# A change to a kernel

A Trainium2 kernel in raw Bass. Each change is traced through the code before it is run; then its result is given, and at the end why.

## The inputs

From the reference program:

~~~python
D_MODEL = 1024
BATCH = 1
SEQ = 256
DEPTH = 1
GRID_W = 64
CTX_LEN = 256
N_MIXERS = 2
CONV_WIDTH = 3
GLA_HEADS = 4
GLA_DK_TOT = D_MODEL // 2
GLA_DV_TOT = D_MODEL
GLA_DK = GLA_DK_TOT // GLA_HEADS
GLA_DV = GLA_DV_TOT // GLA_HEADS
GLA_GATE_RANK = 16
GLA_TAU = 16.0
GLA_CHUNK = 64
D_FF = -(-8 * D_MODEL // (3 * 256)) * 256
N_ADA = 6
EPS = 1e-6
DEPTH_2 = 2
D_FF_2 = 2816
N_NORMS = 6
HEAD_DIM = 64
CONV_CH = 512
CONV_K = 31
SWA_HQ = 8
SWA_HKV = 2
SWA_G = SWA_HQ // SWA_HKV
WINDOW = 128
BLK = 128
FOX_H = 16
AB_IN = 2 * CONV_CH + SWA_HQ * HEAD_DIM + 2 * SWA_HKV * HEAD_DIM
AB_OUT = CONV_CH + SWA_HQ * HEAD_DIM
FOX_IN = 3 * FOX_H * HEAD_DIM + FOX_H
FOX_OUT = FOX_H * HEAD_DIM
NEG = -1e30
_drawn_inputs = setup_inputs
def setup_inputs(seed=0):
    out = dict(first_inputs(seed))
    for name, value in second_inputs(seed + 1).items():
        if name != "x":
            out[name + "_2"] = value
    return out
def setup_inputs(seed=0):
    import zlib
    import numpy as np
    out = dict(_drawn_inputs(seed))
    spreads = {}
    factors = {'norm1_g': 3.016, 'norm2_g': 6.493, 'conv_ln_b_2': 2.976}
    for name, (base, spread) in spreads.items():
        noise = np.random.default_rng([zlib.crc32(name.encode()), seed]).standard_normal(out[name].shape)
        drawn = base * np.exp(spread * noise) if base else spread * noise
        out[name] = __import__('jax').numpy.asarray(drawn.astype(out[name].dtype))
    for name, factor in factors.items():
        out[name] = (out[name] * factor).astype(out[name].dtype)
    return out
~~~

## The kernel

This version passes the check below. Parts that the changes do not touch are left out, as marked.

~~~python
from contextlib import ExitStack
import concourse.bass as bass
from concourse import mybir
ALU = mybir.AluOpType
ACT = mybir.ActivationFunctionType
F32 = mybir.dt.float32
F32R = mybir.dt.float32r
AX_X = mybir.AxisListType.X
P = 128
SEQ = 256
TOKT = SEQ // P
D = 1024
KT = D // P
EPS = 1e-6
NEG = -1e30
SLOT = 2048
NSLOT = 3
# ... lines 18 to 32 left out
FOX_H = 16
GRID_W = 64
CONV, FFN0, FFN1, AB, FFN2, FFN3, FOX, FFN4 = range(8)
UNITS = {CONV: 16, AB: 11, FOX: 16}
BASE = {}
_n = ADA_FIRST
for _s in range(8):
    BASE[_s] = _n
    _n += UNITS.get(_s, FFN_UNITS)
TOTAL = _n
C_CONVW, C_CB, C_LNG, C_LNB, C_PRE = 0, 24, 28, 32, 36
C_G1 = C_PRE + 4 * 8
C_BF = C_G1 + 8
N_PAR = C_BF + 1
# ... lines 47 to 50 left out
NORMED = (CONV, FFN0, AB, FOX)
FOLDED = (FFN1, FFN2, FFN3, FFN4)
FFNS = (FFN0,) + FOLDED
def x_count(b, t, h):
    return 4 * b + 2 * t + h + 1
def xn_count(s, t):
    return 2 * NORMED.index(s) + t + 1
def x_event(s):
    return s if s < 2 else s + 1
FINAL_EVENT = 2
# ... lines 61 to 67 stand in the diff
        o = n - BASE[s]
        if 0 <= o < FFN_UNITS - 1 and (o < 2 or o % 3 != 1):
            second = o == 1 or (o > 1 and o % 3 == 0)
            return C_PRE + 8 * i + (4 if second else 0)
    return None
def block_program(nc, out, **w):
    x_d = w["x"].rearrange("b (t p) d -> p (b t) d", p=P)
# ... lines 75 to 82 left out
    def ffn_weights(s):
        if s == FFN0:
# ... lines 85 to 87 left out
        layer, half = {FFN1: (0, 0), FFN2: (0, 1), FFN3: (1, 0), FFN4: (1, 1)}[s]
# ... lines 89 to 95 left out
    with ExitStack() as ctx:
# ... lines 97 to 100 left out
        ps = ctx.enter_context(nc.psum_tensor("ps", [P, 8, 512], F32))
        raw = sb("raw", [P, NSLOT, SLOT])
        w_hi = sb("w_hi", [P, NSLOT, SLOT], F32R)
        w_lo = sb("w_lo", [P, NSLOT, SLOT], F32R)
        x = sb("x_sb", [P, TOKT, D])
        tmp = sb("tmp", [P, TOKT, D])
        xn = sb("xn", [P, TOKT, D])
        xT_hi = sb("xT_hi", [P, KT, SEQ], F32R)
        xT_lo = sb("xT_lo", [P, KT, SEQ], F32R)
# ... lines 110 to 116 left out
        rows = sb("rows", [P, 4, D])
        ident = sb("ident", [P, P])
# ... lines 119 to 121 left out
        par = sb("par", [P, N_PAR])
# ... lines 123 to 184 left out
        hi_ready = sem("hi_ready")
        hi_piece = sem("hi_piece")
        raw_done = sem("raw_done")
        w_used = sem("w_used")
# ... lines 189 to 213 left out
        y_tok0 = sem("y_tok0")
        y_sq = sem("y_sq")
        y_std = sem("y_std")
        y_rstd = sem("y_rstd")
# ... lines 218 to 221 left out
        t_done = sem("t_done")
# ... lines 223 to 226 left out
        xT_hi_ok = sem("xT_hi_ok")
        xT_ok = sem("xT_ok")
        rows_landed = sem("rows_landed")
        out_landed = sem("out_landed")
        up_tok0 = sem("up_tok0")
# ... lines 232 to 277 left out
        d_raw_v = sem("d_raw_v")
        d_ok = sem("d_ok")
        def slot_of(n):
            return n % NSLOT
        def weight_count(n):
            return n - ADA_FIRST + 1
        def y_unit(b):
# ... lines 285 to 290 stand in the diff
        EVAC_AB = 10
        def ffn_index(s):
            return (FFN0, FFN1, FFN2, FFN3, FFN4).index(s)
        block = ctx.enter_context(nc.Block())
        @block.sync
        def _(sp):
            def load(n, j, dst_src):
# ... lines 298 to 300 left out
                for dst, src in dst_src:
                    sp.dma_start(dst, src).then_inc(landed[slot_of(n)], 16)
            def columns(n, wd, k0, c0, width, kts=4):
                dst = raw[:, slot_of(n), 0:kts * width].rearrange("p (k c) -> p k c", k=kts)
                h = kts // 2
                return [(dst[:, i:i + h, :], wd[:, k0 + i:k0 + i + h, c0:c0 + width]) for i in (0, h)]
            def pair_rows(n, wd, k):
                dst = raw[:, slot_of(n), :].rearrange("p (k c) -> p k c", k=2)
                return [(dst[:, i:i + 1, :], wd[:, bass.ds(k + i, 1), :]) for i in range(2)]
            def up_unit(n, gate, up, k0, c0):
                dst = raw[:, slot_of(n), :].rearrange("p (k h c) -> p k h c", k=4, h=2)
                return [(dst[:, :, i, :], wd[:, k0:k0 + 4, bass.ds(c0, FCH)]) for i, wd in enumerate((gate, up))]
            def load_rows(s):
# ... lines 314 to 318 left out
                sp.dma_start(rows[:, 1, :], post).then_inc(rows_landed, 16)
                if s + 1 in NORMED:
                    sp.dma_start(rows[:, 0, :], norm_row(*PRE_ROW[s + 1])).then_inc(rows_landed, 16)
# ... lines 322 to 350 left out
            sp.dma_start(rows[:, 0, :], w["norm2_g"].to_broadcast([P, D])).then_inc(g2_row_landed, 16)
# ... lines 352 to 397 left out
            for t in range(TOKT):
                for h in range(2):
                    sp.wait_ge(x_new, x_count(FFN4, t, h))
                    c = slice(h * 512, (h + 1) * 512)
# ... lines 402 to 404 left out
        def _(pe):
            def product(o, a_hi, a_lo, b_hi, b_lo, first, last):
                pe.matmul(o, a_hi, b_lo, start=first, stop=False, skip_group_check=True)
                pe.matmul(o, a_hi, b_hi, start=False, stop=False, skip_group_check=True)
                return pe.matmul(o, a_lo, b_hi, start=False, stop=last, skip_group_check=True)
            def unit(n, j=0):
                pe.wait_ge(raw_done, n + 1 + NSLOT * j)
                return w_hi[:, slot_of(n), :], w_lo[:, slot_of(n), :]
            def tok(t):
                return slice(t * P, (t + 1) * P)
            def turn_x(s, t):
                if s in NORMED:
                    pe.wait_ge(xn_done, xn_count(s, t))
# ... lines 418 to 429 stand in the diff
                    c = slice(k * 512, (k + 1) * 512)
                    mm = product(ps[:, t, :], xT_hi[:, k0 + k, tok(t)], xT_lo[:, k0 + k, tok(t)], hi[:, c], lo[:, c],
                                 k0 + k == 0, k0 + k == KT - 1)
                return mm
            def turn_hid(s, j):
                for f in range(2):
                    for t in range(TOKT):
                        tr = pe.transpose(ps[:, 2, f * SEQ + t * P:f * SEQ + (t + 1) * P], hid[:, t, tok(f)], ident[:, :])
                tr.then_inc(hT_ps, 1)
            def down_part(n, aT_hi, aT_lo, k0, t, first, last, j=0, ks=(0, 1)):
                hi, lo = unit(n, j)
                for k in ks:
                    for h in range(2):
                        c = slice(k * D + h * 512, k * D + (h + 1) * 512)
                        mm = product(ps[:, 4 + 2 * t + h, :], aT_hi[:, k0 + k, tok(t)], aT_lo[:, k0 + k, tok(t)],
                                     hi[:, c], lo[:, c], first and k == 0, last and k == 1)
                return mm
# ... lines 447 to 462 stand in the diff
                    pe.wait_ge(hid_done, 2 * NCH * f + 1 + 2 * j_hid)
                    up_part(n_a, 0, 0, j)
                    pe.wait_ge(hid_done, 2 * NCH * f + 2 + 2 * j_hid)
                    up_part(n_a, 0, 1, j).then_inc(w_used, 1)
                    turn_hid(s, j_hid)
                    up_part(n_a + 1, 4, 0, j).then_inc(up_tok0, 1)
                    up_part(n_a + 1, 4, 1, j).then_inc(w_used, 1)
                    pe.wait_ge(hT_ok, NCH * f + j_hid + 1)
                    down_part(n_a + 2, hT_hi, hT_lo, 0, 0, first, False, j)
                    down_part(n_a + 2, hT_hi, hT_lo, 0, 1, first, False, j).then_inc(w_used, 1)
# ... lines 473 to 476 left out
                if s == FFN0:
# ... lines 478 to 480 left out
                up_part(last - 3, 0, 0)
                pe.wait_ge(hid_done, 2 * (NCH * f + NCH - 1))
                up_part(last - 3, 0, 1).then_inc(w_used, 1)
                turn_hid(s, NCH - 2)
                up_part(last - 2, 4, 0).then_inc(up_tok0, 1)
                up_part(last - 2, 4, 1).then_inc(w_used, 1)
                if s == FFN0:
                    pe.wait_ge(ada_row_a, 3)
                    gate_row(1)
                pe.wait_ge(hT_ok, NCH * (f + 1) - 1)
                down_part(last - 1, hT_hi, hT_lo, 0, 0, False, False, ks=(0,))
                pe.wait_ge(hid_done, 2 * NCH * (f + 1))
                turn_hid(s, NCH - 1)
                down_part(last - 1, hT_hi, hT_lo, 0, 0, False, False, ks=(1,))
                down_part(last - 1, hT_hi, hT_lo, 0, 1, False, False).then_inc(w_used, 1)
# ... lines 496 to 503 stand in the diff
                    for k in range(4):
                        if ready and k % 2 == 0:
                            pe.wait_ge(xT_ok, 2 * u + k // 2 + 1)
                        for c in range(4):
                            w_k = [v[:, k * 512 + c * P:k * 512 + (c + 1) * P] for v in (hi, lo)]
                            mm = product(ps[:, bank + c // 2, (c % 2) * SEQ:(c % 2 + 1) * SEQ], *w_k,
                                         xT_hi[:, 4 * u + k, :], xT_lo[:, 4 * u + k, :],
                                         u == 0 and k == 0 and c % 2 == 0, u == 1 and k == 3)
                    mm.then_inc(w_used, 1)
            def token_part(n, second, bank, t):
                hi, lo = unit(n)
                for k in range(4):
                    c = slice(k * 512, (k + 1) * 512)
                    kt = 4 * second + k
                    mm = product(ps[:, bank, :], xT_hi[:, kt, tok(t)], xT_lo[:, kt, tok(t)], hi[:, c], lo[:, c],
                                 kt == 0, kt == KT - 1)
                return mm
            def pair_part(n, h, bank):
                hi, lo = unit(n)
                for k in range(4 * h, 4 * h + 4):
                    for c in range(2):
                        w_k = [v[:, k * 256 + c * P:k * 256 + (c + 1) * P] for v in (hi, lo)]
                        mm = product(ps[:, bank, c * SEQ:(c + 1) * SEQ], *w_k, xT_hi[:, k, :], xT_lo[:, k, :],
                                     k == 0 and c == 0, k == KT - 1)
                if h == 1:
                    mm.then_inc(w_used, 1)
            def row_everywhere(banks, acc):
                for h in range(2):
                    mm = pe.matmul(ps[:, banks + h, :], ones[:, :], acc[:, h * 512:(h + 1) * 512], start=True, stop=True)
                mm.then_inc(ada_ps, 1)
# ... lines 534 to 538 left out
            def scores(s, i):
# ... lines 540 to 545 left out
                for g in range(2):
                    r = slice(g * DH, (g + 1) * DH)
                    mm = pe.matmul(ps[:, item_bank(i) + g, P:3 * P], q[r, i, P:SEQ], key(s, i)[r, :], start=True, stop=True)
                mm.then_inc(s_ps, 1)
            def turn_probs(s, i):
                pe.wait_ge(p_done, first_item[s] + i + 1)
                for g in range(2):
                    for b in range(3):
                        tr = pe.transpose(ps[:, item_bank(i) + g, tok(b)], p_of[s][:, i % 2, g, tok(b)], ident[:, :])
                tr.then_inc(pT_psd, 1)
            def head_outputs(s, i):
# ... lines 557 to 559 left out
                for b, o, p in ((0, slice(0, P), slice(0, P)), (0, slice(P, SEQ), slice(P, 2 * P)), (1, slice(P, SEQ), slice(2 * P, 3 * P))):
                    for g in range(2):
                        r = slice(g * DH, (g + 1) * DH)
                        mm = pe.matmul(ps[r, o_bank, o], value(s, i, g, b), pT_of[s][:, i % 2, g, p],
                                       start=b == 0, stop=p.start != P)
                mm.then_inc(o_ps, 1)
            pe.wait_ge(consts, 1)
            pe.wait_ge(c_landed, 16)
            pe.transpose(ps[:, 5, 0:KT], cond_rows[:, :], ident[0:KT, 0:KT]).then_inc(c_ps, 1)
            pe.wait_ge(par_landed, 224)
            pe.transpose(ps[:, 6, 0:N_PAR], par_rows[0:N_PAR, 0, :], ident[0:N_PAR, 0:N_PAR])
            pe.transpose(ps[:, 7, 0:P], par_rows[:, 1, :], ident[:, :]).then_inc(par_ps, 1)
            for t in range(TOKT):
                pe.wait_ge(xn_done, t + 1)
                for k in range(KT):
                    tr = pe.transpose(ps[:, k // 2, (k % 2) * SEQ + t * P:(k % 2) * SEQ + (t + 1) * P], xn[:, t, tok(k)], ident[:, :])
                    if t == 1 and k % 2:
                        tr.then_inc(xT_ps, 1)
            pe.wait_ge(raw_done, ADA_FIRST)
            for h in range(2):
                for part_k in (4 * h, KT + 4 * h):
                    for k in range(part_k, part_k + 4):
                        mm = pe.matmul(ps[:, 4 + h, k:k + 1], ada_sum0[:, k * P:(k + 1) * P], ones[:, 0:1], start=True, stop=True)
                mm.then_inc(mod_ps, 1)
            n = BASE[CONV]
            pe.wait_ge(par_ready, 3)
            for m in range(6):
# ... lines 587 to 591 left out
                if m == 3:
                    pe.wait_ge(ada_v_add, 2 * ADA_CH)
                    row_everywhere(0, tmp[:, 0, :])
            pe.wait_ge(ada_row_a, 1)
            pe.wait_ge(ada_v_add, 4 * ADA_CH)
            row_everywhere(0, tmp[:, 1, :])
            pe.wait_ge(evac_v, 4)
            pe.wait_ge(evac_a, 2)
            for i in range(4):
                pe.wait_ge(yT_ok, i // 2 + 1)
                first, last = i == 0, i == 3
                mm = down_part(n + 12 + i, yT_hi, yT_lo, 2 * i, 0, first, last)
                if last:
                    mm.then_inc(y_tok0, 1)
                down_part(n + 12 + i, yT_hi, yT_lo, 2 * i, 1, first, last).then_inc(w_used, 1)
                if i == 2:
                    pe.wait_ge(ada_p_done, ADA_CH)
                    row_everywhere(2, ada_acc)
            ffn(FFN0)
# ... lines 611 to 626 stand in the diff
            def turn_glu(t):
                pe.wait_ge(evac_v, 5 + t)
                for c in range(CCT):
                    tr = pe.transpose(ps[:, t, tok(c)], sig[:, t, tok(c)], ident[:, :])
                tr.then_inc(glu_ps, 1)
            turn_glu(0)
            token_part(n + 3, 1, 7, 1).then_inc(w_used, 1)
            hi, lo = unit(n + 4)
            for k in range(KT):
                product(ps[:, 2, 0:SEQ], hi[:, k * 256:k * 256 + P], lo[:, k * 256:k * 256 + P], xT_hi[:, k, :], xT_lo[:, k, :],
                        k == 0, k == KT - 1)
            turn_glu(1)
            for t in range(TOKT):
                for k in range(KT):
                    c = slice(k * 256 + P, (k + 1) * 256)
                    mm = product(ps[:, 3, tok(t)], xT_hi[:, k, tok(t)], xT_lo[:, k, tok(t)], hi[:, c], lo[:, c],
                                 k == 0, k == KT - 1)
            mm.then_inc(w_used, 1)
            pair_part(n + 5, 0, 4)
            pair_part(n + 5, 1, 4)
            def long_conv(c):
                for m in range(TAPM):
                    for q in range(4):
                        mm = pe.matmul(ps[32 * q:32 * q + 32, 6 + c // 2, (c % 2) * SEQ:(c % 2 + 1) * SEQ],
                                       tap_w[m // 4][:, m % 4, 4 * c + q, :], rep[:, q, c, m:m + SEQ],
                                       start=m == 0, stop=m == TAPM - 1, skip_group_check=True)
                mm.then_inc(conv_pe, 1)
# ... lines 654 to 674 left out
            for t in range(TOKT):
                for c in range(CCT):
                    tr = pe.transpose(ps[:, 6 + t, tok(c)], acc31[:, c, tok(t)], ident[:, :])
                tr.then_inc(ln_ps, 1)
# ... lines 679 to 683 left out
            for t in range(TOKT):
                for c in range(CCT):
                    tr = pe.transpose(ps[:, 6 + c // 2, (c % 2) * SEQ + t * P:(c % 2) * SEQ + (t + 1) * P],
                                      ln_y[:, t, tok(c)], ident[:, :])
                tr.then_inc(lnT_ps, 1)
# ... lines 689 to 692 left out
            down_part(n + 7, yT_hi, yT_lo, 4, 1, True, False).then_inc(w_used, 1)
            down_part(n + 8, yT_hi, yT_lo, 6, 1, False, False).then_inc(w_used, 1)
            pe.wait_ge(yT_ok, 3)
            down_part(n + 9, yT_hi, yT_lo, 0, 0, False, False)
            down_part(n + 9, yT_hi, yT_lo, 0, 1, False, False).then_inc(w_used, 1)
            down_part(n + 10, yT_hi, yT_lo, 2, 0, False, True).then_inc(y_tok0, 1)
            down_part(n + 10, yT_hi, yT_lo, 2, 1, False, True).then_inc(w_used, 1)
            ffn(FFN2)
            ffn(FFN3)
            n = BASE[FOX]
            def value_part(u, t):
                mm = token_part(n + u, u % 2, 4 + 2 * (u // 2) + t, t)
                if t == 1:
                    mm.then_inc(w_used, 1)
# ... lines 707 to 710 left out
            def distance_rows(quad):
                if quad:
                    pe.wait_ge(d_raw_a, quad)
                    pe.wait_ge(d_raw_v, quad)
                for i in (2 * quad, 2 * quad + 1):
                    for g in range(2):
                        h = 2 * i + g
                        r = slice(32 * (h % 4), 32 * (h % 4) + FOX_H)
                        mm = pe.matmul(ps[:, h % 4, 0:SEQ], ident[r, r.start + h:r.start + h + 1].to_broadcast([FOX_H, P]), cT[r, :],
# ... lines 720 to 733 stand in the diff
                mm = product(ps[:, 0, 0:SEQ], zf_hi[:, k, :], zf_lo[:, k, :], xT_hi[:, k, :], xT_lo[:, k, :], k == 0, k == KT - 1)
            mm.then_inc(zf_p, 1)
            value_part(1, 1)
            value_part(2, 0)
            value_part(2, 1)
            pe.wait_ge(zf_v, 1)
            for t in range(TOKT):
                tr = pe.transpose(ps[:, 0, SEQ + t * FOX_H:SEQ + (t + 1) * FOX_H], cT[0:FOX_H, tok(t)], ident[0:FOX_H, 0:FOX_H])
            tr.then_inc(zf_p, 1)
            value_part(3, 0)
            pe.wait_ge(zf_a, 2)
            distance_rows(0)
            value_part(3, 1)
# ... lines 747 to 753 left out
            def out_part(u, t):
                pe.wait_ge(oT_ok, 4 + 2 * (u - 12) + 2)
                mm = down_part(n + u, yT_hi, yT_lo, 2 * (u - 12), t, u == 12, u == 15)
                if t == 1:
                    mm.then_inc(w_used, 1)
                elif u == 15:
                    mm.then_inc(y_tok0, 1)
# ... lines 761 to 780 left out
        def _(act):
            warmed = [0]
            def warm_up(func):
                c = warmed[0]
                warmed[0] += 1
                act.activation(warm[:, c:c + 1], eps[:, 0:1], func)
            def split(n, j=0, wait_used=True):
                v = weight_count(n) - 1
                if n >= TOTAL:
                    return
                act.wait_ge(landed[slot_of(n)], 32 * (n // NSLOT + 1 + j) if isinstance(j, int) else j * 32 + 32 * (n // NSLOT + 1))
                if not (isinstance(j, int) and v + NSLOT * j < NSLOT):
                    act.wait_ge(w_used, v - NSLOT + 1 + NSLOT * j)
                g = gain_column(n)
                if g is None:
                    act.activation(w_hi[:, slot_of(n), :], raw[:, slot_of(n), :], ACT.Copy).then_inc(hi_ready, 1)
                else:
                    for k in range(4):
                        c = slice(k * 512, (k + 1) * 512)
                        a = act.activation(w_hi[:, slot_of(n), c], raw[:, slot_of(n), c], ACT.Copy, scale=par[:, g + k:g + k + 1])
                    a.then_inc(hi_ready, 1)
            def split_late(n):
                if n >= TOTAL:
# ... lines 804 to 814 stand in the diff
                act.activation(stat[:, 1, c:c + 1], stat[:, 0, c:c + 1], ACT.Sqrt, bias=eps[:, 0:1]).then_inc(std, 1)
            def root_y(b, t):
                act.wait_ge(w_used if t else y_tok0, weight_count(y_unit(b)) if t else b + 1)
                e = 2 * (b - FFN1) + t
                square_root(STAT_Y + e, ps[:, 4 + 2 * t:6 + 2 * t, :].rearrange("p b n -> p (b n)"), xn[:, t, :],
                            y_sq, y_std, e + 1)
            def root_x(e, t):
                square_root(2 * e + t, x[:, t, :], (tmp if e else xn)[:, t, :], x_sq, x_std, 2 * e + t + 1)
            def turned_hi(s, t):
# ... lines 824 to 834 stand in the diff
                def after(t):
                    if b == FFN0:
                        act.wait_ge(x_mid, t + 1)
# ... lines 838 to 845 stand in the diff
                    split(BASE[s] + 2)
                    turned_hi(s, 1)
# ... lines 848 to 853 stand in the diff
                    before(1)
                    split(BASE[s] + 2)
                    turned_hi(s, 1)
                else:
                    after(0)
                    after(1)
                if func is not None:
                    warm_up(func)
            def ffn(s):
                f, n = ffn_index(s), BASE[s]
                v = weight_count(n)
                def gates(j):
                    for t in range(TOKT):
                        if t == 0:
                            act.wait_ge(up_tok0, NCH * f + 1 + j)
                        else:
                            act.wait_ge(w_used, v + 1 if isinstance(j, int) and j == 0 else v + 3 * j)
                        c = 2 * x_event(s) + t
                        act.activation(sil[:, t, :], ps[:, t, 0:FCH], ACT.Silu,
                                       scale=stat[:, 2, c:c + 1] if s in FOLDED else 1.0).then_inc(sil_done, 1)
                def turned(j, dst):
                    act.wait_ge(hT_ps, NCH * f + 1 + j)
                    act.activation(dst, ps[:, 2, :].rearrange("p (f c) -> p f c", f=2), ACT.Copy).then_inc(hT_hi_ok, 1)
# ... lines 877 to 888 left out
                def gate_row(h):
                    act.wait_ge(ada_ps, 4 + h)
                    act.activation(rows[:, 2, h * 512:(h + 1) * 512], ps[:, 3, :], ACT.Copy).then_inc(ada_row_a, 1)
# ... lines 892 to 925 left out
            act.activation(par[:, :], ps[:, 6, 0:N_PAR], ACT.Copy).then_inc(par_ready, 1)
            act.activation(cw31[:, :], ps[:, 7, 0:P], ACT.Copy).then_inc(par_ready, 1)
# ... lines 928 to 932 left out
            for k in range(0, KT, 2):
                act.wait_ge(xnT_ok, k // 2 + 1)
                act.activation(xT_hi[:, k:k + 2, :], xnT[:, k:k + 2, :], ACT.Copy).then_inc(xT_hi_ok, 1)
# ... lines 936 to 938 left out
            for k in range(2, 18):
                m = (k - 4) // 2
                if k % 2 == 0 and 0 <= m < 6:
                    act.wait_ge(w_used, weight_count(n + 2 * m + 1))
                    if m % 3 == 0:
                        if m == 3:
                            act.wait_ge(evac_v, 1)
                        act.activation(gate_c[:, :, :].rearrange("p a b -> p (a b)"),
                                       ps[:, 6:8, :].rearrange("p b n -> p (b n)"), ACT.Copy).then_inc(evac_a, 1)
                    if m % 3 == 2:
                        h = m // 3
                        act.wait_ge(evac_v, 2 * h + 2)
                        act.activation(yT_hi[:, 4 * h:4 * h + 4, :], conv_y[:, :, :], ACT.Copy).then_inc(yT_hi_ok, 1)
# ... lines 952 to 955 left out
                if k == 11:
                    act.wait_ge(ada_ps, 1)
                    act.activation(rows[:, 1, :], ps[:, 0:2, :].rearrange("p b n -> p (b n)"), ACT.Copy).then_inc(ada_row_a, 1)
            act.wait_ge(ada_ps, 3)
            act.activation(rows[:, 3, :], ps[:, 2:4, :].rearrange("p b n -> p (b n)"), ACT.Copy).then_inc(ada_row_a, 1)
# ... lines 961 to 972 left out
            def probs_out(s, i):
                act.wait_ge(pT_psd, first_item[s] + i + 1)
                act.activation(pT_of[s][:, i % 2, 0, :], ps[:, item_bank(i), 0:384], ACT.Copy).then_inc(pT_okA, 1)
            def outputs_hi(s, i):
                act.wait_ge(o_ps, first_item[s] + i + 1)
                act.activation(yT_hi[:, out_kt[s] + i, :], ps[:, item_bank(i), 0:SEQ], ACT.Copy).then_inc(oT_hi_ok, 1)
# ... lines 979 to 984 left out
            def glu_out(t):
                act.wait_ge(glu_ps, t + 1)
                act.activation(glu_y[:, :, t * P:(t + 1) * P],
                               ps[:, t, :].rearrange("p (c n) -> p c n", c=CCT), ACT.Copy).then_inc(evac_a, 1)
            def conv_out(c):
                act.wait_ge(conv_pe, 2 * (c // 2) + 2)
                act.activation(acc31[:, c, :], ps[:, 6 + c // 2, (c % 2) * SEQ:(c % 2 + 1) * SEQ], ACT.Identity,
                               bias=par[:, C_CB + c:C_CB + c + 1]).then_inc(conv_done, 1)
            def queries_out(u):
                act.wait_ge(w_used, weight_count(n + u))
                i = 2 * (u - 5)
                act.activation(q_ab[:, i:i + 2, :], ps[:, u - 1, :].rearrange("p (a c) -> p a c", a=2),
                               ACT.Copy).then_inc(evac_a, 1)
            split(n + 3)
            act.wait_ge(w_used, weight_count(n + 1))
# ... lines 1000 to 1007 left out
            act.wait_ge(w_used, weight_count(n + 4))
            for g in range(SWA_HKV):
                r = slice(g * DH, (g + 1) * DH)
                act.activation(k_ab[r, g, :], ps[r, 2, 0:SEQ], ACT.Copy).then_inc(evac_a, 1)
# ... lines 1012 to 1014 left out
            act.activation(v_ab.rearrange("p a b -> p (a b)"), ps[:, 3, 0:SEQ], ACT.Copy).then_inc(evac_a, 1)
# ... lines 1016 to 1034 left out
            warm_up(ACT.Sqrt)
            for t in range(TOKT):
                act.wait_ge(ln_stat, t + 1)
                act.activation(zf[:, 7, 8 * t + 2:8 * t + 3], zf[:, 7, 8 * t + 1:8 * t + 2], ACT.Sqrt, bias=eps[:, 0:1]).then_inc(ln_std, 1)
            warm_up(ACT.Silu)
            probs_out(AB, 3)
            outputs_hi(AB, 3)
            act.wait_ge(lnT_ps, 2)
            for c in range(CCT):
                a = act.activation(ab_y[:, c, :], ps[:, 6 + c // 2, (c % 2) * SEQ:(c % 2 + 1) * SEQ], ACT.Silu,
                                   scale=par[:, C_LNG + c:C_LNG + c + 1], bias=par[:, C_LNB + c:C_LNB + c + 1])
# ... lines 1046 to 1051 stand in the diff
            between(AB, ACT.Silu)
            ffn(FFN2)
            between(FFN2, ACT.Silu)
            ffn(FFN3)
            between(FFN3, ACT.Exp)
            n = BASE[FOX]
            act.wait_ge(zf_p, 1)
            act.activation(zf_4[:, 0, :], ps[:, 0, 0:SEQ], ACT.Identity, bias=par[:, C_BF:C_BF + 1]).then_inc(zf_a, 1)
# ... lines 1060 to 1071 left out
            def values_out(h):
                act.wait_ge(w_used, weight_count(n + 2 * h + 1))
                act.activation(v_fox[:, :, h * 512:(h + 1) * 512], ps[:, 4 + 2 * h:6 + 2 * h, :], ACT.Copy).then_inc(evac_a, 1)
            def heads_out(u):
                act.wait_ge(w_used, weight_count(n + u))
                i = 2 * ((u - 4) // 2)
                act.activation((k_fox if u % 2 else q_fox)[:, i:i + 2, :],
                               ps[:, 4 + u % 4, :].rearrange("p (a c) -> p a c", a=2), ACT.Copy).then_inc(evac_a, 1)
# ... lines 1080 to 1084 left out
            act.activation(zf[:, 6, :], ps[:, 0, SEQ:SEQ + 2 * FOX_H], ACT.Copy, scale=-1.0).then_inc(zf_a, 1)
# ... lines 1086 to 1093 left out
            distances(6)
            for i in range(FOX_H // 2):
                if i < 7:
                    heads_out(5 + i)
                if i:
                    probs_out(FOX, i - 1)
                split(n + 8 + i)
# ... lines 1101 to 1106 stand in the diff
            split_late(n + 17)
            between(FOX, ACT.Silu)
            ffn(FFN4)
            between(FFN4)
        @block.vector
        def _(dve):
            chained = [0]
# ... lines 1114 to 1117 left out
            def split(n, j=0):
                if n >= TOTAL:
                    return
                dve.wait_ge(hi_ready, weight_count(n) + NSLOT * j)
                g = gain_column(n)
                if g is None:
                    dve.tensor_tensor(w_lo[:, slot_of(n), :], raw[:, slot_of(n), :], w_hi[:, slot_of(n), :].bitcast(F32),
# ... lines 1125 to 1131 left out
            def split_piece(n, pieces):
# ... lines 1133 to 1135 left out
                for k in pieces:
                    if k == 3:
                        dve.wait_ge(hi_ready, weight_count(n))
                    else:
                        dve.wait_ge(hi_piece, 3 * LATE.index(n) + k + 1)
                    c = slice(k * 512, (k + 1) * 512)
                    lo, v, hi = w_lo[:, slot_of(n), c], raw[:, slot_of(n), c], w_hi[:, slot_of(n), c].bitcast(F32)
                    if g is None:
                        o = dve.tensor_tensor(lo, v, hi, ALU.subtract)
                    else:
                        o = dve.scalar_tensor_tensor(lo, v, par[:, g + k:g + k + 1], hi, ALU.mult, ALU.subtract)
                    if k == 3:
                        o.then_inc(raw_done, 1)
            def reciprocal_root(c, std, rstd, count):
                dve.wait_ge(std, count)
                dve.reciprocal(stat[:, 2, c:c + 1], stat[:, 1, c:c + 1]).then_inc(rstd, 1)
                dve.wait_ge(rstd, count)
# ... lines 1153 to 1175 stand in the diff
                if b == FFN0:
                    o.then_inc(x_mid, 1)
                    r = rms_x(FINAL_EVENT, t)
                    for h in range(2):
                        c = slice(h * 512, (h + 1) * 512)
                        dve.scalar_tensor_tensor(x[:, t, c], x[:, t, c], r, rows[:, 1, c], ALU.mult, ALU.mult).then_inc(x_new, 1)
            def norm_x(s, t):
                r = rms_x(x_event(s), t)
                o = dve.scalar_tensor_tensor(xn[:, t, :], x[:, t, :], r, rows[:, 0, :], ALU.mult, ALU.mult)
                if s == FFN0:
                    o.then_inc(xn_part, 1)
                    dve.wait_ge(xn_part, t + 1)
                    o = dve.tensor_tensor(xn[:, t, :], xn[:, t, :], rows[:, 3, :], ALU.add)
                o.then_inc(xn_done, 1)
            def turned_lo(s, t):
# ... lines 1191 to 1197 stand in the diff
                if b > CONV:
                    dve.wait_ge(rows_landed, rows_count(b))
                if s < 8:
                    split_piece(BASE[s] + 1, (0, 1, 2))
                residual(b, 0)
                if s < 8:
                    split_piece(BASE[s] + 1, (3,))
                if s in FOLDED:
# ... lines 1206 to 1210 left out
                elif s in NORMED:
# ... lines 1212 to 1252 left out
            for k in range(KT):
                dve.wait_ge(landed[slot_of(k)], 32 * (k // NSLOT + 1))
# ... lines 1255 to 1258 left out
                if k in (4, 5):
                    t = k - 4
                    dve.tensor_scalar(xn[:, t, :], x[:, t, :], rms_x(0, t), None, ALU.mult).then_inc(xn_done, 1)
            n = BASE[CONV]
            dve.wait_ge(par_ready, 3)
            def modulation(h):
# ... lines 1265 to 1267 left out
                dve.scalar_tensor_tensor(mod[:, 1, c], ps[:, 4 + h, KT + 4 * h:KT + 4 * h + 4], 1.0, par[:, C_G1 + 4 * h:C_G1 + 4 * h + 4],
                                         ALU.add, ALU.mult).then_inc(mod_ok, 1)
# ... lines 1270 to 1280 left out
            for b in range(KT // 2):
# ... lines 1282 to 1287 left out
                dve.wait_ge(xT_hi_ok, b + 1)
                dve.tensor_tensor(xT_lo[:, 2 * b:2 * b + 2, :], xnT[:, 2 * b:2 * b + 2, :],
                                  xT_hi[:, 2 * b:2 * b + 2, :].bitcast(F32), ALU.subtract).then_inc(xT_ok, 1)
# ... lines 1291 to 1301 left out
            for k in range(2, 18):
                m = (k - 4) // 2
                if k % 2 == 0 and 0 <= m < 6 and m % 3:
                    h = m // 3
                    dve.wait_ge(w_used, weight_count(n + 2 * m + 1))
# ... lines 1307 to 1313 left out
                    else:
# ... lines 1315 to 1317 left out
                        dve.tensor_tensor(conv_y.rearrange("p a b -> p (a b)"), ps[:, 4:6, :].rearrange("p b n -> p (b n)"),
                                          conv_acc.rearrange("p a b -> p (a b)"), ALU.mult).then_inc(evac_v, 1)
# ... lines 1320 to 1342 left out
            dve.scalar_tensor_tensor(rows[:, 0, :], ps[:, 0:2, :].rearrange("p b n -> p (b n)"), 1.0, rows[:, 0, :],
                                     ALU.add, ALU.mult).then_inc(ada_row_v, 1)
# ... lines 1345 to 1347 left out
            def scaled(s, i, bias, sink=None):
# ... lines 1349 to 1352 left out
                dve.scalar_tensor_tensor(p[:, i % 2, :, :], ps[:, item_bank(i):item_bank(i) + 2, 0:384], DH ** -0.5, bias,
                                         ALU.mult, ALU.add).then_inc(s_sb, 1)
# ... lines 1355 to 1365 left out
                dve.tensor_scalar(soft[:, 1, c:c + 4], soft[:, 0 if sink is None else 4, c:c + 4], -1.0, None,
                                  ALU.mult).then_inc(m_ok, 1)
# ... lines 1368 to 1394 left out
            def glu(t):
                dve.tensor_tensor(sig.rearrange("p a b -> p (a b)")[:, t * 512:(t + 1) * 512], ps[:, 6 + t, :],
                                  sig.rearrange("p a b -> p (a b)")[:, t * 512:(t + 1) * 512], ALU.mult).then_inc(evac_v, 1)
# ... lines 1398 to 1403 left out
            dve.wait_ge(w_used, weight_count(n + 3))
# ... lines 1405 to 1436 left out
            for t in range(TOKT):
                dve.tensor_scalar(ln_y[:, t, :], ps[:, 6 + t, :], zf[:, 7, 8 * t:8 * t + 1], zf[:, 7, 8 * t + 3:8 * t + 4],
                                  ALU.subtract, ALU.mult).then_inc(ln_out, 1)
# ... lines 1440 to 1456 left out
            dve.scalar_tensor_tensor(zf_4[:, 1, :], zf_4[:, 0, :], -1.0, zf_4[:, 0, :], ALU.mult, ALU.min).then_inc(zf_z, 1)
# ... lines 1458 to 1494 left out
        def _(pool):
# ... lines 1496 to 1542 left out
            for i, section in enumerate(ADA_V):
                pool.dma_start(tmp[0:1, i, :], w["ada_b"][:, section * D:(section + 1) * D]).then_inc(ada_v_bias, 16)
# ... lines 1545 to 1609 left out
~~~

## The check

Each version is built for the chip and then run in the instruction-level simulator with its race detector on. The run must end, and the outputs must be finite and agree with the reference within bounds. A version can fail by a data race, a semaphore race, a deadlock, NaN or inf, wrong values, a read of memory that it has not written, or a refusal by the build. The simulator fills memory that was never written with NaN and refuses most reads of bytes that still belong to an earlier tile. The race detector takes semaphore waits and drains, with what follows from them, as order. Queue order serves between TensorE's matmuls and transposes, except in the row-tile case below; on another engine it does not order a compute instruction's write after an earlier compute instruction's read, whatever the distance. It also counts as data races, when nothing orders them, two engines on one PSUM bank and 32-partition quadrant, reads included; two matmuls from different row tiles of one tiling mode into one bank and quadrant; and two Pool instructions in which different Q7 cores both read or both write the same 16 partitions, the cores being counted from each operand's start partition. A wait on an engine's compute instruction covers its earlier compute instructions. Most reads of SBUF or PSUM bytes last written under another tensor's name are refused, padding included.

## Change 1, to the kernel above

~~~diff
--- before.py
+++ after.py
@@ -61,7 +61,7 @@
 STAT_Y = 18
 def rows_count(b):
     return 16 * sum(1 + (i + 1 in NORMED) for i in range(FFN0, b + 1))
-WARM_TURNED, WARM_FOLDED, WARM_FINAL, WARM_NORMED = 4, 5, 12, 18
+WARM_FINAL, WARM_NORMED = 12, 6
 LATE = [BASE[s] + 1 for s in range(FFN0, FFN4 + 1)]
 def gain_column(n):
     for i, s in enumerate(FOLDED):
@@ -285,6 +285,8 @@
             return BASE[b] + UNITS.get(b, FFN_UNITS) - 1
         first_item = {AB: 0, FOX: 4}
         out_kt = {AB: 4, FOX: 0}
+        def turn_bank(s, t, h):
+            return 2 + h if s in FFNS else 2 * t + h
         def item_bank(i):
             return 2 * ((i + 1) % 2)
         CONV_BANK = (6, 2, 4, 6, 2, 4)
@@ -418,12 +420,27 @@
                 for h in range(2):
                     if s in FOLDED:
                         pe.wait_ge(x_new, x_count(s - 1, t, h))
+                    if s in FFNS and t == 1:
+                        pe.wait_ge(xT_ok, 4 * s + h + 1)
                     for k in range(4):
-                        tr = pe.transpose(ps[:, 2 * t + h, tok(k)], (xn if s in NORMED else x)[:, t, tok(4 * h + k)], ident[:, :])
+                        tr = pe.transpose(ps[:, turn_bank(s, t, h), tok(k)], (xn if s in NORMED else x)[:, t, tok(4 * h + k)], ident[:, :])
                     tr.then_inc(xT_ps, 1)
             def keep_warm(count, bank=3):
                 for _ in range(count):
                     pe.matmul(ps[:, bank, 0:P], ones[:, :], ones[:, :], start=True, stop=True)
+            def fresh_part(s, n, h, t, bank):
+                hi, lo = unit(n)
+                pe.wait_ge(xT_hi_ok, 4 * s + 2 * t + h + 1)
+                for k in range(4):
+                    c = slice(k * 512, (k + 1) * 512)
+                    x_k = xT_hi[:, 4 * h + k, tok(t)]
+                    pe.matmul(ps[:, bank, :], x_k, lo[:, c], start=h == 0 and k == 0, stop=False, skip_group_check=True)
+                    pe.matmul(ps[:, bank, :], x_k, hi[:, c], start=False, stop=False, skip_group_check=True)
+                pe.wait_ge(xT_ok, 4 * s + 2 * t + h + 1)
+                for k in range(4):
+                    mm = pe.matmul(ps[:, bank, :], xT_lo[:, 4 * h + k, tok(t)], hi[:, k * 512:(k + 1) * 512], start=False,
+                                   stop=h == 1 and k == 3, skip_group_check=True)
+                return mm
             def up_part(n, k0, t, j=0):
                 hi, lo = unit(n, j)
                 for k in range(4):
@@ -447,16 +464,11 @@
             def ffn(s):
                 f, n = ffn_index(s), BASE[s]
                 turn_x(s, 0)
-                keep_warm(WARM_TURNED)
-                pe.wait_ge(xT_ok, 4 * s + 1)
-                up_part(n, 0, 0)
+                fresh_part(s, n, 0, 0, 0)
                 turn_x(s, 1)
-                pe.wait_ge(xT_ok, 4 * s + 2)
-                up_part(n + 1, 4, 0).then_inc(up_tok0, 1)
-                pe.wait_ge(xT_ok, 4 * s + 3)
-                up_part(n, 0, 1).then_inc(w_used, 1)
-                pe.wait_ge(xT_ok, 4 * s + 4)
-                up_part(n + 1, 4, 1).then_inc(w_used, 1)
+                fresh_part(s, n + 1, 1, 0, 0).then_inc(up_tok0, 1)
+                fresh_part(s, n, 0, 1, 1).then_inc(w_used, 1)
+                fresh_part(s, n + 1, 1, 1, 1).then_inc(w_used, 1)
                 def gate_row(h):
                     pe.matmul(ps[:, 3, :], ones[:, :], ada_acc[:, h * 512:(h + 1) * 512], start=True, stop=True).then_inc(ada_ps, 1)
                 def chunk(n_a, j_hid, j, first):
@@ -496,8 +508,10 @@
                 pe.wait_ge(hT_ok, NCH * (f + 1))
                 down_part(last, yT_hi, yT_lo, 0, 0, False, True).then_inc(y_tok0, 1)
                 down_part(last, yT_hi, yT_lo, 0, 1, False, True).then_inc(w_used, 1)
-                if s != FFN4:
-                    keep_warm(WARM_FOLDED if s + 1 in FOLDED and s > FFN0 else WARM_FINAL if s == FFN0 else WARM_NORMED)
+                if s == FFN0:
+                    keep_warm(WARM_FINAL)
+                elif s + 1 in NORMED:
+                    keep_warm(WARM_NORMED)
             def channel_chunk(n, bank, ready=False):
                 for u in range(2):
                     hi, lo = unit(n + u)
@@ -611,16 +625,11 @@
             ffn(FFN1)
             n = BASE[AB]
             turn_x(AB, 0)
-            keep_warm(WARM_TURNED)
-            pe.wait_ge(xT_ok, 4 * AB + 1)
-            token_part(n, 0, 4, 0)
+            fresh_part(AB, n, 0, 0, 4)
             turn_x(AB, 1)
-            pe.wait_ge(xT_ok, 4 * AB + 2)
-            token_part(n + 1, 1, 4, 0)
-            pe.wait_ge(xT_ok, 4 * AB + 3)
-            token_part(n, 0, 5, 1).then_inc(w_used, 1)
-            pe.wait_ge(xT_ok, 4 * AB + 4)
-            token_part(n + 1, 1, 5, 1).then_inc(w_used, 1)
+            fresh_part(AB, n + 1, 1, 0, 4)
+            fresh_part(AB, n, 0, 1, 5).then_inc(w_used, 1)
+            fresh_part(AB, n + 1, 1, 1, 5).then_inc(w_used, 1)
             token_part(n + 2, 0, 6, 0)
             token_part(n + 3, 1, 6, 0).then_inc(a_tok0, 1)
             token_part(n + 2, 0, 7, 1).then_inc(w_used, 1)
@@ -720,14 +729,10 @@
                                        start=True, stop=True, tile_position=(r.start, 0))
                     mm.then_inc(d_ps, 1)
             turn_x(FOX, 0)
-            keep_warm(WARM_TURNED)
-            pe.wait_ge(xT_ok, 4 * FOX + 1)
-            value_part(0, 0)
+            fresh_part(FOX, n, 0, 0, 4)
             turn_x(FOX, 1)
-            pe.wait_ge(xT_ok, 4 * FOX + 2)
-            value_part(1, 0)
-            pe.wait_ge(xT_ok, 4 * FOX + 3)
-            value_part(0, 1)
+            fresh_part(FOX, n + 1, 1, 0, 4)
+            fresh_part(FOX, n, 0, 1, 5).then_inc(w_used, 1)
             pe.wait_ge(xT_ok, 4 * FOX + 4)
             pe.wait_ge(zf_ok, 2)
             for k in range(KT):
@@ -804,11 +809,13 @@
                     return
                 act.wait_ge(landed[slot_of(n)], 32 * (n // NSLOT + 1))
                 act.wait_ge(w_used, weight_count(n) - NSLOT)
+                for k in range(3):
+                    late_quarter(n, k).then_inc(hi_piece, 1)
+            def late_quarter(n, k):
                 g = gain_column(n)
-                for k in range(4):
-                    c = slice(k * 512, (k + 1) * 512)
-                    act.activation(w_hi[:, slot_of(n), c], raw[:, slot_of(n), c], ACT.Copy,
-                                   scale=1.0 if g is None else par[:, g + k:g + k + 1]).then_inc(hi_ready if k == 3 else hi_piece, 1)
+                c = slice(k * 512, (k + 1) * 512)
+                return act.activation(w_hi[:, slot_of(n), c], raw[:, slot_of(n), c], ACT.Copy,
+                                      scale=1.0 if g is None else par[:, g + k:g + k + 1])
             def square_root(c, src, junk, sq, std, count):
                 act.activation(junk, src, ACT.Square, scale=D ** -0.5, accum_out=stat[:, 0, c:c + 1]).then_inc(sq, 1)
                 act.wait_ge(sq, count)
@@ -824,11 +831,9 @@
                 for h in range(2):
                     act.wait_ge(xT_ps, 4 * s + 2 * t + h + 1)
                     act.activation(xT_hi[:, 4 * h:4 * h + 4, t * P:(t + 1) * P],
-                                   ps[:, 2 * t + h, :].rearrange("p (k c) -> p k c", k=4), ACT.Copy).then_inc(xT_hi_ok, 1)
+                                   ps[:, turn_bank(s, t, h), :].rearrange("p (k c) -> p k c", k=4), ACT.Copy).then_inc(xT_hi_ok, 1)
             def between(b, func=None):
                 s = b + 1
-                if b not in FFNS:
-                    warm_up(ACT.Sqrt)
                 def before(t):
                     act.wait_ge(x_new, x_count(b, t, 1))
                     root_x(x_event(s), t)
@@ -838,8 +843,14 @@
                         root_x(FINAL_EVENT, t)
                     elif b > FFN0:
                         root_y(b, t)
+                def last_quarter():
+                    late_quarter(BASE[s] + 1, 3).then_inc(hi_ready, 1)
+                if b <= FFN0:
+                    last_quarter()
                 if s in FOLDED:
                     after(0)
+                    if b > FFN0:
+                        last_quarter()
                     turned_hi(s, 0)
                     after(1)
                     before(0)
@@ -848,6 +859,8 @@
                     before(1)
                 elif s in NORMED:
                     after(0)
+                    if b > FFN0:
+                        last_quarter()
                     before(0)
                     after(1)
                     turned_hi(s, 0)
@@ -1046,6 +1059,7 @@
             a.then_inc(ab_y_ok, 1)
             act.wait_ge(ab_y_ok, 1)
             act.activation(yT_hi[:, 0:4, :], ab_y, ACT.Copy).then_inc(yT_hi_ok, 1)
+            warm_up(ACT.Sqrt)
             split(n + 10)
             split(n + 11)
             split_late(n + 12)
@@ -1101,6 +1115,7 @@
                 exps(FOX, i)
                 if i:
                     outputs_hi(FOX, i - 1)
+            warm_up(ACT.Sqrt)
             probs_out(FOX, 7)
             split(n + 16)
             outputs_hi(FOX, 7)
@@ -1153,23 +1168,24 @@
                 return stat[:, 2, c:c + 1]
             def rms_x(e, t):
                 return reciprocal_root(2 * e + t, x_std, x_rstd, 2 * e + t + 1)
-            def output(t):
-                return ps[:, 4 + 2 * t:6 + 2 * t, :].rearrange("p b n -> p (b n)")
             def residual(b, t):
                 if b == FFN0:
                     dve.wait_ge(ada_row_a, 4)
                 if b <= FFN0:
                     dve.wait_ge(w_used if t else y_tok0, weight_count(y_unit(b)) if t else b + 1)
-                    dve.tensor_tensor(tmp[:, t, :], output(t), rows[:, 2 if b else 1, :], ALU.mult).then_inc(t_done, 1)
                     scale = 1.0
                 else:
                     e = 2 * (b - FFN1) + t
                     r = reciprocal_root(STAT_Y + e, y_std, y_rstd, e + 1)
-                    dve.scalar_tensor_tensor(tmp[:, t, :], output(t), r, rows[:, 1, :], ALU.mult, ALU.mult).then_inc(t_done, 1)
                     scale = 1.0 if b in (AB, FOX) else 0.5
-                dve.wait_ge(t_done, 2 * b + t + 1)
                 for h in range(2):
                     c = slice(h * 512, (h + 1) * 512)
+                    if b <= FFN0:
+                        o = dve.tensor_tensor(tmp[:, t, c], ps[:, 4 + 2 * t + h, :], rows[:, 2 if b else 1, c], ALU.mult)
+                    else:
+                        o = dve.scalar_tensor_tensor(tmp[:, t, c], ps[:, 4 + 2 * t + h, :], r, rows[:, 1, c], ALU.mult, ALU.mult)
+                    o.then_inc(t_done, 1)
+                    dve.wait_ge(t_done, 4 * b + 2 * t + h + 1)
                     o = dve.scalar_tensor_tensor(x[:, t, c], tmp[:, t, c], scale, x[:, t, c], ALU.mult, ALU.add)
                     if b != FFN0:
                         o.then_inc(x_new, 1)
@@ -1191,7 +1207,7 @@
                 for h in range(2):
                     at = xT_lo[:, 4 * h:4 * h + 4, t * P:(t + 1) * P]
                     dve.wait_ge(xT_hi_ok, 4 * s + 2 * t + h + 1)
-                    dve.tensor_tensor(at, ps[:, 2 * t + h, :].rearrange("p (k c) -> p k c", k=4),
+                    dve.tensor_tensor(at, ps[:, turn_bank(s, t, h), :].rearrange("p (k c) -> p k c", k=4),
                                       xT_hi[:, 4 * h:4 * h + 4, t * P:(t + 1) * P].bitcast(F32), ALU.subtract).then_inc(xT_ok, 1)
             def between(b):
                 s = b + 1
~~~

### Trace

1. The diff, in order.
- Constants: `WARM_TURNED` and `WARM_FOLDED` go; `WARM_FINAL` stays 12; `WARM_NORMED` becomes 6.
- `turn_bank(s,t,h)`: FFN stages turn x through banks 2 and 3 for both t; others keep 2t+h.
- `turn_x`: FFN stages with t=1 wait `xT_ok` >= 4s+h+1.
- `fresh_part`: eight stationary-hi matmuls after `xT_hi_ok`, then four lo ones after `xT_ok`.
- `ffn`, AB and FOX: first parts become `fresh_part` into banks 0/1 or 4/5; warm-up matmuls go.
- `split_late`: three quarters; `late_quarter(...,3)` moves into `between`.
- `turned_hi` and `turned_lo` use `turn_bank`.
- `warm_up(ACT.Sqrt)` moves.
- `residual`: tmp product by halves; `t_done` becomes 4b+2t+h+1.

2. Does the t=1 turn overwrite bank 2 or 3 while t=0 is being read? For FFN0 (s=1), `turned_hi(1,0)` h=0 raises `xT_hi_ok` to 5. `turned_lo` waits 5, reads bank 2 and raises `xT_ok` to 5. The t=1 turn of h=0 waits 4*1+0+1 = 5; h=1 waits 6. `xT_ok` follows the DVE read, and the DVE read follows the ACT read through `xT_hi_ok`, so both readers of the bank have finished. For FFN4 (s=7) the waits are 29 and 30. CONV gives four increments (KT/2 pairs) and every later stage gives four, so the base 4s holds.

3. Who used banks 2 and 3 before t=0, now that the first turn goes there instead of to 0 and 1? For FFN0, `row_everywhere(2, ada_acc)` wrote 2:4 and ACT copied it into `rows[:, 3, :]`. `turn_x(FFN0,0)` waits `xn_done` 3. That follows `rms_x`, hence the ACT `root_x`, which is later in the ACT program than the copy, and a wait on an engine's compute instruction covers its earlier compute instructions. DVE's own earlier reads are covered by `xn_done` itself. The conv evacuations of bank 2 are covered the same way.

4. For folded stages, `x_new` of (s-1,0,h) follows DVE's use of `y_std` (or `x_std` for FFN0), which follows `root_y` or `root_x` on ACT. Thus `turn_hid` readers in bank 2, attention items 2 or 6 in banks 2 and 3, and `gate_row` in bank 3 have all ended. `keep_warm` also writes bank 3, but from TensorE, in queue order. For FFN0 that 12-long call stood at the same place, and its ordering against the gate row copy is unchanged.

5. `fresh_part` arithmetic. FFN: (n,0,0,bank 0), (n+1,1,0,bank 0), (n,0,1,bank 1), (n+1,1,1,bank 1). Start is set only at h=0,k=0, on the lo-weight product. By the Trainium skill's PSUM page, a first matmul clears the has-written bits of its whole bank × quadrants, and later ones add where the bit is set and overwrite where it is clear. Between the two bank-0 parts come only transposes into 2 and 3 (AB and FOX: transposes 2,3 and sums 4,5), so no other start touches the open group. Terms per k: x_hi·lo, x_hi·hi, x_lo·hi, the same three as `product`. The x index is 4h+k, w column k*512; both agree with `up_part` and `token_part`. No fault in the values.

6. Are banks 0/1 and 4/5 free when written? Bank 0 last held gate/up sums; `hid_done` 2*NCH*(f+1) was awaited in the previous ffn, and step 4 covers AB and FOX. Banks 4 and 5 for AB: `fresh_part(AB,n,0,0,4)` waits `xT_hi_ok` 13, after `xn_done` for t=0, after both halves of `residual(FFN1,0)`. Bank 5 follows also. Banks 6 and 7 are written after the t=1 parts, so after `residual(FFN1,1)`.

7. Semaphore counts on TensorE. `w_used` was raised by (n, t=1), then (n+1, t=1); the new order is the same, and `up_tok0` comes after n+1, t=0. The SiLU of t=1 waits v+1, so its sum is complete. In FOX, (n, t=1) now carries the increment that `value_part(0,1)` gave; `value_part(1,1)` continues bank 5 without a start. `value_part(2,0)` is untouched.

8. The late quarter. After `split_late`, `hi_piece` has +3, and the following call on ACT is `between` for AB and FOX. `hi_ready` is raised in `last_quarter` before `split(BASE[s] + 2)`, so unit order is kept. DVE pieces 0 to 2 wait `3 * LATE.index(n) + k + 1`, unchanged, and piece 3 waits `hi_ready`. For b=CONV and FFN0 the call is first; for b>FFN0 it comes after `after(0)`. For b=FFN4, s=8 goes to the else branch, so no `BASE[8]` lookup occurs. The landed and used waits precede it on the same queue. The ffn call of `split_late` is in lines left out.

9. Can it deadlock? Folded: ACT `root_y(b,0)` waits `y_tok0` b+1, which PE reaches without unit BASE[s]+1. Then quarter 3, `turned_hi(s,0)`. DVE: pieces 0-2, `residual(b,0)` needing `y_std`, piece 3. PE: turn t=0, first fresh part needing `xT_ok` 4s+1, then turn t=1. `turned_lo(s,0)` needs nothing from turn t=1. Should the hidden DVE lines put `residual(b,1)` first, its `y_std` comes from `after(1)`, which follows `turned_hi(s,0)` and asks only for finished PE work. FFN0: `after(0)` awaits `x_mid` 1, raised before DVE waits for `x_std`. `split(BASE+2)` awaits release of unit n-1, already done. No cycle appears.

10. `residual` by halves. b=0: counts 1,2,3,4; b=7,t=1,h=1: 28+2+1+1 = 32, one increment per half and two per t, so each wait meets its own product. The operand is one fp32 PSUM bank [P,512], one SBUF row half, a legal form with one PSUM tensor input. `scale` is set in both branches, and `r` in the else branch, where the product needs it. ACT's junk write to `tmp` waits `x_new` of h=1 (or `x_mid`), after both reads. The order of the next product in `tmp` after that junk write comes from `x_std`. Any other wait on `t_done` would sit in omitted lines, `load_rows` among them; the printed ones are all converted.

11. `x_new` for h=0 now precedes DVE's read of the second bank. PE, released by it, writes only bank 2 before it waits for h=1's `x_new`, and banks 4 to 7 much later behind h=1's chain. No bank meets.

12. Warm-up columns: three uses go, two come, so `warm` cannot overflow. The Sqrt warm-up reads only `eps`. Printed uses of the two removed constants are all gone.

13. Weighing: no printed line shows a fault. The riskiest new access is the t=1 transpose into bank 2+h, closed by `pe.wait_ge(xT_ok, 4 * s + h + 1)`; the residual doubt is an unseen `t_done` wait or constant use. The forecast is a pass.

Verdict before the run: it passes the check (chance of passing: 85 in 100).

### Result

The version passed the check. It also gave the right result on a Trainium2 chip.

## Why change 1 passed

A near version failed with a data race:

~~~text
PsumBankConflict: PSUM bank conflict (core 0): PE WRITE(ps) and the earlier DVE READ(ps) both use PSUM bank 0, partitions 0-31, and nothing orders them: the earlier instruction is DVE instruction #108 and engine PE is only synchronized with DVE instructions through #104.
Prior Instruction I-6060 : DVE TensorTensor wait:S[xT_hi_ok]>=5 out=[dt.float32r@xT_lo_set:[[2048, 128], [256, 4], [1, 128]]] in=[dt.float32@ps_set:[[4096, 128], [1, 512]], dt.float32@xT_hi_set:[[2048, 128], [256, 4], [1, 128]]] op=AluOpType.subtract  update:S[xT_ok]++1
[cut]
~~~

From that version to this one (the hunks that bear on the fault; 5 others are left out):

~~~diff
--- before.py
+++ after.py
@@ -286,4 +286,6 @@
         first_item = {AB: 0, FOX: 4}
         out_kt = {AB: 4, FOX: 0}
+        def turn_bank(s, t, h):
+            return 2 + h if s in FFNS else 2 * t + h
         def item_bank(i):
             return 2 * ((i + 1) % 2)
@@ -419,6 +421,8 @@
                     if s in FOLDED:
                         pe.wait_ge(x_new, x_count(s - 1, t, h))
+                    if s in FFNS and t == 1:
+                        pe.wait_ge(xT_ok, 4 * s + h + 1)
                     for k in range(4):
-                        tr = pe.transpose(ps[:, 2 * t + h, tok(k)], (xn if s in NORMED else x)[:, t, tok(4 * h + k)], ident[:, :])
+                        tr = pe.transpose(ps[:, turn_bank(s, t, h), tok(k)], (xn if s in NORMED else x)[:, t, tok(4 * h + k)], ident[:, :])
                     tr.then_inc(xT_ps, 1)
             def keep_warm(count, bank=3):
@@ -826,5 +832,5 @@
                     act.wait_ge(xT_ps, 4 * s + 2 * t + h + 1)
                     act.activation(xT_hi[:, 4 * h:4 * h + 4, t * P:(t + 1) * P],
-                                   ps[:, 2 * t + h, :].rearrange("p (k c) -> p k c", k=4), ACT.Copy).then_inc(xT_hi_ok, 1)
+                                   ps[:, turn_bank(s, t, h), :].rearrange("p (k c) -> p k c", k=4), ACT.Copy).then_inc(xT_hi_ok, 1)
             def between(b, func=None):
                 s = b + 1
@@ -1194,5 +1208,5 @@
                     at = xT_lo[:, 4 * h:4 * h + 4, t * P:(t + 1) * P]
                     dve.wait_ge(xT_hi_ok, 4 * s + 2 * t + h + 1)
-                    dve.tensor_tensor(at, ps[:, 2 * t + h, :].rearrange("p (k c) -> p k c", k=4),
+                    dve.tensor_tensor(at, ps[:, turn_bank(s, t, h), :].rearrange("p (k c) -> p k c", k=4),
                                       xT_hi[:, 4 * h:4 * h + 4, t * P:(t + 1) * P].bitcast(F32), ALU.subtract).then_inc(xT_ok, 1)
             def between(b):
~~~

The easiest place to break is the early start in `fresh_part`. Apart from the weights' `raw_done`, it waits only for `xT_hi_ok` before its first eight matmuls, so it orders PE behind ACT's read of the turned x. DVE's read in `turned_lo` comes later, and `xT_ok` is awaited only before the last four matmuls.

In the near version the turn went to bank `2 * t + h`, which is bank 0 for t=0, h=0. `fresh_part(s, n, 0, 0, 0)` also writes bank 0. The message names the `turned_lo` subtract of FFN0: it waits `xT_hi_ok>=5` (4*1+0+0+1), reads ps from its start (512 columns) and updates `xT_ok`. PE was synchronized with DVE only through #104, short of #108. The PE write is likely that first matmul.

Here `return 2 + h if s in FFNS else 2 * t + h` puts the FFN turns in banks 2 and 3, away from sums in 0 and 1. AB and FOX turn in 0 to 3 and put their `fresh_part` sums in 4 and 5. Both t now share banks 2 and 3, so `pe.wait_ge(xT_ok, 4 * s + h + 1)` guards the t=1 turn; a version without it is not run. The kernel before the change was protected by `pe.wait_ge(xT_ok, 4 * s + 1)` before `up_part`. The deciding rule, two engines on one bank and quadrant with reads included, is in the message and in the Trainium skill's PSUM page.

The trace in hindsight. Steps 2 and 6 decided it. Step 2 rightly closes the t=1 reuse of banks 2 and 3 (waits 5 and 6 for FFN0, 29 and 30 for FFN4). No step tests the near version's pair by name, `fresh_part`'s start after `xT_hi_ok` against `turned_lo`; separate banks follow from steps 1, 2 and 5.

Step 6 is false in "Bank 0 last held gate/up sums; `hid_done` 2*NCH*(f+1) was awaited in the previous ffn". That fits only FFN1 and FFN3. Before FFN0, bank 0 held `row_everywhere(0, ...)`, which step 6 leaves out; before FFN2 and FFN4 it held AB or FOX data, which step 6 leaves to step 4. The chains of steps 3 and 4 cover those.

Steps 8, 9 and 10 rested partly on left-out lines; the pass settles the doubts over `t_done` and the removed constants for the simulator.

To carry over. When matmuls are moved ahead of a wait that covered a second engine's read of PSUM, check that their output bank is not one that engine may still be reading; if the reads are moved to shared banks, check the wait before each reuse.
